# A change to a kernel

A Trainium2 kernel in raw Bass. Each change is traced through the code before it is run; then its result is given, and at the end why.

## The inputs

From the reference program:

~~~python
D_MODEL = 2048
BATCH = 1
SEQ = 128
DEPTH = 2
DEC_BATCH = 1
DEC_SEQ = 128
PAST_LEN = 128
GRID_W = 64
ROPE_THETA = 10000.0
Q_BLOCK = 128
EPS = 1e-6
HEAD_DIM = 128
N_EVEN = (DEPTH + 1) // 2
N_ODD = DEPTH // 2
DA_HEADS = 8
DA_SUB = HEAD_DIM // 2
GQ_HEADS = 8
GQ_KV_HEADS = 2
GQ_REP = GQ_HEADS // GQ_KV_HEADS
ML_HEADS = 8
ML_DK = 128
ML_DV = 128
ML_CHUNK = 64
ML_CONV = 3
MLA_HEADS = 8
MLA_Q_RANK = 512
MLA_KV_RANK = 256
MLA_NOPE = 128
MLA_ROPE = 64
MLA_V = 128
D_FF = 5632
FFN_CONV = 3
EVEN_WIDTHS = (DA_HEADS * HEAD_DIM, DA_HEADS * HEAD_DIM, DA_HEADS * HEAD_DIM,
               GQ_HEADS * HEAD_DIM, GQ_KV_HEADS * HEAD_DIM, GQ_KV_HEADS * HEAD_DIM)
ODD_WIDTHS = (ML_HEADS * ML_DK, ML_HEADS * ML_DK, ML_HEADS * ML_DV, ML_HEADS * ML_DV,
              4 * ML_HEADS, MLA_Q_RANK, MLA_KV_RANK, MLA_ROPE)
EVEN_IN = sum(EVEN_WIDTHS)
ODD_IN = sum(ODD_WIDTHS)
EVEN_MIX = DA_HEADS * HEAD_DIM + GQ_HEADS * HEAD_DIM
~~~

The reference program's inputs, by name, type and shape:

~~~text
x_prompt: float32 [1, 128, 2048]
x_sample: float32 [1, 128, 2048]
cache_da_k: float32 [1, 1, 8, 2, 128, 64]
cache_da_v: float32 [1, 1, 8, 128, 128]
cache_gq_k: float32 [1, 1, 2, 128, 128]
cache_gq_v: float32 [1, 1, 2, 128, 128]
cache_mla_ckv: float32 [1, 1, 128, 256]
cache_mla_kpe: float32 [1, 1, 128, 64]
state_ml_C: float32 [1, 1, 2, 8, 128, 128]
state_ml_n: float32 [1, 1, 2, 8, 128]
state_ml_m: float32 [1, 1, 2, 8]
c: float32 [1, 2048]
c_ctx: float32 [2048]
norm1_g: float32 [2, 2048]
norm2_g: float32 [2, 2048]
w_mod: float32 [2, 2048, 12288]
b_mod: float32 [2, 12288]
even_w_in: float32 [1, 2048, 4608]
even_w_out: float32 [1, 2048, 2048]
da_lambda: float32 [1, 4, 64]
da_subln_g: float32 [1, 128]
gq_q_norm_g: float32 [1, 128]
gq_k_norm_g: float32 [1, 128]
odd_w_in: float32 [1, 2048, 4960]
odd_w_out: float32 [1, 2048, 2048]
ml_conv_w: float32 [1, 3, 2048]
ml_conv_b: float32 [1, 2048]
ml_gate_b: float32 [1, 32]
ml_norm_g: float32 [1, 128]
mla_q_norm_g: float32 [1, 512]
mla_w_uq: float32 [1, 512, 1536]
mla_kv_norm_g: float32 [1, 256]
mla_w_ukv: float32 [1, 256, 2048]
ffn_w_up: float32 [2, 2048, 11264]
ffn_conv_w: float32 [2, 3, 11264]
ffn_conv_b: float32 [2, 11264]
ffn_w_down: float32 [2, 5632, 2048]
final_norm_g: float32 [2048]
~~~

## The kernel

This version passes the check below. Parts that the changes do not touch are left out, as marked.

~~~python
from contextlib import ExitStack
import concourse.bass as bass
import numpy as np
from concourse import mybir
F32 = mybir.dt.float32
F32R = mybir.dt.float32r
ALU = mybir.AluOpType
ACT = mybir.ActivationFunctionType
X_AXIS = mybir.AxisListType.X
P = 128
D = 2048
KD = D // P
T = 128
NT = 2 * T
DEPTH = 2
# ... lines 16 to 19 left out
SUB = 64
Q_RANK, KV_RANK = 512, 256
NOPE = 128
D_FF = 5632
# ... lines 24 to 28 left out
RAW = 8
SPLIT = 4
CHUNKS = 2
SLABW = 512
GROUP = SLABW // P
MOD_SLABS = KD // CHUNKS
BATCH = 4
LEAD_COLUMNS = 48
MOD_GROUPS = 6 * D // SLABW
# ... lines 38 to 47 left out
def constants():
    c = np.zeros((P, NCONST), np.float32)
    c[:, C_IDENT:C_IDENT + P] = np.eye(P)
    c[:, C_ONES:C_ONES + P] = 1.0
    t = np.arange(T)
    for width, rot, cos, sin in ((SUB, C_ROT_SUB, C_COS_SUB, C_SIN_SUB), (P, C_ROT_HD, C_COS_HD, C_SIN_HD)):
        quarter = width // 4
        inv = np.float32(10000.0) ** (-np.arange(quarter, dtype=np.float32) / quarter)
        for f in range(P):
            g = f % width
            axis, half, j = g // (2 * quarter), (g // quarter) % 2, g % quarter
            pos = (t // GRID_W if axis == 0 else t % GRID_W).astype(np.float32)
            angle = pos * inv[j]
            c[f, cos:cos + T] = np.cos(angle)
            c[f, sin:sin + T] = np.sin(angle)
# ... lines 63 to 66 left out
    c[:, C_MASK:C_MASK + T] = np.where(t[:, None] <= t[None, :], 0.0, MASKED)
    c[:, C_MASK + T:C_MASK + 2 * T] = np.where(t[:, None] >= t[None, :], 0.0, MASKED)
    for direction in range(2):
        for kind in range(2):
# ... lines 71 to 76 left out
PARAMS = (
    ("b_mod", DEPTH * 6 * KD), ("norm1_g", DEPTH * KD), ("norm2_g", DEPTH * KD), ("final_norm_g", KD),
    ("ffn_conv_w", DEPTH * 3 * 2 * KF), ("ffn_conv_b", DEPTH * 2 * KF), ("ml_conv_w", 3 * 2 * HEADS),
    ("ml_conv_b", 2 * HEADS), ("c_ctx", KD), ("c", KD), ("da_subln_g", 1), ("gq_q_norm_g", 1),
    ("gq_k_norm_g", 1), ("ml_norm_g", 1), ("mla_q_norm_g", Q_RANK // P), ("mla_kv_norm_g", KV_RANK // P),
)
ODD_TAIL = ((4 * D // 2, 416), (4 * D // 2 + 416, 448))
PCOL = {}
_at = 0
for _name, _rows in PARAMS:
    PCOL[_name] = _at
    _at += _rows
NPAR = _at
def slabs_of(w, starts, width=SLABW):
    rows = w.reshape(-1, CHUNKS, P, w.shape[1]).transpose(0, 2, 1, 3)
    return np.ascontiguousarray(np.stack([rows[:, :, :, n:n + width] for n in starts]))
def laid_out(given):
    def features_first(a):
        return np.ascontiguousarray(np.moveaxis(a, -1, 0))
    out = {"constants": constants()}
    out["params"] = np.ascontiguousarray(np.concatenate([given[n].reshape(-1, P) for n, _ in PARAMS]).T)
    tokens = np.concatenate([given["x_prompt"][0], given["x_sample"][0]])
    out["x"] = np.ascontiguousarray(tokens.T.reshape(KD, P, NT).transpose(1, 0, 2))
    out["da_lambda"] = given["da_lambda"]
    da_k = given["cache_da_k"][0, 0].transpose(1, 3, 0, 2).reshape(P, HEADS, T)
    gq_k = features_first(given["cache_gq_k"][0, 0]).reshape(P, KV_HEADS, T)
    out["k_cache"] = np.ascontiguousarray(np.concatenate([da_k, gq_k], axis=1))
    values = np.concatenate([given["cache_da_v"][0, 0], given["cache_gq_v"][0, 0]])
    out["v_cache"] = np.ascontiguousarray(values.transpose(1, 0, 2))
    out["ckv_cache"] = np.ascontiguousarray(given["cache_mla_ckv"][0, 0].T.reshape(2, P, T).transpose(1, 0, 2))
    out["kpe_cache"] = np.ascontiguousarray(given["cache_mla_kpe"][0, 0].T)
    state = np.concatenate([given["state_ml_C"][0, 0], given["state_ml_n"][0, 0][..., None]], axis=-1)
# ... lines 109 to 115 stand in the diff
    for n, (n0, width) in enumerate(ODD_TAIL):
        out[f"odd_w_tail{n}"] = slabs_of(given["odd_w_in"][0], [n0], width)[0]
    out["odd_w_out"] = slabs_of(given["odd_w_out"][0], range(0, D, SLABW))
    ups = [n + half for n in range(0, D_FF, SLABW) for half in (0, D_FF)]
    for l in range(DEPTH):
        out[f"ffn_w_up{l}"] = slabs_of(given["ffn_w_up"][l], ups)
        out[f"ffn_w_down{l}"] = slabs_of(given["ffn_w_down"][l], range(0, D, SLABW))
    out["mla_w_uq"] = slabs_of(given["mla_w_uq"][0], range(0, 4 * 384, 384), 384)
    out["mla_w_ukv"] = slabs_of(given["mla_w_ukv"][0], range(0, D, SLABW))
    return out
class Tally:
    def __init__(self, sem):
        self.sem, self.base = sem, 0
    def at(self, n):
# ... lines 130 to 135 left out
class Phase:
    def __init__(self, load, iters, groups, per_group, mods=0, iter0=0, by_halves=True, one_bank=False, after_one_bank=False):
        self.load, self.iters, self.groups, self.per_group, self.mods, self.iter0 = \
            load, iters, groups, per_group, mods, iter0
        self.one_bank, self.after_one_bank = one_bank, after_one_bank
        own = [("own", g, k) for g in range(groups) for k in range(per_group)]
        mod = [("mod", g, k) for g in range(mods) for k in range(MOD_SLABS)]
        self.paired = bool(own and mod)
        self.seq = [] if self.paired else own + mod
        for n in range(0, len(own) if self.paired else 0, BATCH):
            self.seq += own[n:n + BATCH] + mod[n:n + BATCH]
        self.slabs = len(self.seq)
        self.own_at = [s for s, slab in enumerate(self.seq) if slab[0] == "own"]
        self.mod_at = [s for s, slab in enumerate(self.seq) if slab[0] == "mod"]
        self.ends = [self.seq.index(("own", g, per_group - 1)) for g in range(groups)]
        self.mod_ends = [self.seq.index(("mod", j, MOD_SLABS - 1)) for j in range(mods)]
# ... lines 152 to 158 stand in the diff
    def mod_slab(self, i, m):
        return (self.mod0 + i * self.mods) * MOD_SLABS + m
    def used(self, i, s):
        if self.seq[s][0] == "own":
            return "own", self.own(i, self.own_at.index(s)) + 1
        return "mod", self.mod_slab(i, self.mod_at.index(s)) + 1
    def group(self, i, g):
        return self.group0 + i * self.groups + g
    def half(self, i, g):
        return self.half0 + i * self.groups + g
    def mod_group(self, i, j):
        return self.mod0 + i * self.mods + j
    def loads_of(self, slot):
        return (self.slabs - slot + RAW - 1) // RAW if self.slabs > slot else 0
    def mod_bank(self, j):
        return MOD_BANK if self.one_bank else MOD_BANK + j % 2
    def first_bank(self, g):
# ... lines 176 to 197 stand in the diff
        return
    body(0, True, False)
    if iters > 2:
        with eng.Fori(1, iters - 1) as i:
            body(i, False, False)
    body(iters - 1, False, True)
def over(ap, n):
    return ap.unsqueeze(len(ap.shape)).broadcast_to([*ap.shape, n])
def trunk(nc, ins, outs):
    ctx = ExitStack()
    with ctx:
        def sb(name, shape, dt=F32, scope=ctx):
            return scope.enter_context(nc.sbuf_tensor(name, shape, dt))
        def tally(name):
            return Tally(ctx.enter_context(nc.semaphore(name)))
        raw = sb("raw", [P, RAW, CHUNKS, SLABW])
        w_hi = sb("w_hi", [P, SPLIT, CHUNKS, SLABW], F32R)
        w_lo = sb("w_lo", [P, SPLIT, CHUNKS, SLABW], F32R)
        x = sb("x", [P, KD, NT])
        const = sb("const", [P, NCONST])
        par = sb("par", [P, NPAR])
        mod = sb("mod", [P, DEPTH, 6 * KD, 2])
        norm_gain = sb("norm_gain", [P, DEPTH, 2, KD, 2])
        cond = sb("cond", [P, KD, QUAD])
        mod_rows = sb("mod_rows", [P, 2, SLABW])
        mod_sums = sb("mod_sums", [P, GROUP, 2])
# ... lines 224 to 233 left out
        landed = [tally(f"landed{s}") for s in range(RAW)]
# ... lines 235 to 243 left out
        paired = tally("paired")
# ... lines 245 to 274 left out
        def slab_of(w, n, k):
            if isinstance(n, int):
                return w[n, k]
            return w[bass.ds(n, 1), k].rearrange("a p c n -> p (a c) n")
        def plain(w, first, groups_per_iter):
            def load(sp, slot, i, g, k):
                return sp.dma_start(raw[:, slot], slab_of(w, i * groups_per_iter + (g + first), k))
            return load
        def half_rows(w, first):
            def load(sp, slot, i, g, k):
                return sp.dma_start(raw[:, slot], slab_of(w, g, first + k))
            return load
        def odd_tail_load(sp, slot, i, g, k):
            return sp.dma_start(raw[:, slot, :, 0:ODD_TAIL[g][1]], ins[f"odd_w_tail{g}"][k])
        def uq_load(sp, slot, i, g, k):
            return sp.dma_start(raw[:, slot, :, 0:384], ins["mla_w_uq"][g, k])
        def ukv_load(sp, slot, i, g, k):
            return sp.dma_start(raw[:, slot], ins["mla_w_ukv"][2 * g + k, 0])
        KS = KD // CHUNKS
        ph = {
            "mod": Phase(None, 4, 0, 0, mods=2),
# ... lines 296 to 303 stand in the diff
            "uq": Phase(uq_load, 1, 4, Q_RANK // (P * CHUNKS), by_halves=False),
            "ukv": Phase(ukv_load, 1, 2, 2, by_halves=False),
            ("out_a", 1): Phase(half_rows(ins["odd_w_out"], 0), 1, 4, KS // 2),
            ("out_b", 1): Phase(half_rows(ins["odd_w_out"], KS // 2), 1, 4, KS // 2),
            ("up", 1): Phase(plain(ins["ffn_w_up1"], 0, 2), 11, 2, KS),
# ... lines 309 to 323 stand in the diff
            if what == "own":
                wait(sp, hi_done.sem, count)
                wait(sp, lo_done.sem, count)
            else:
                wait(sp, mod_used.sem, count)
# ... lines 329 to 350 stand in the diff
            return landed[slot].sem, 16 * (f.slot0[slot] + i * f.loads_of(slot) + s // RAW + 1)
        def split_hi(act, f, i, o):
            q, s = f.own(i, o), f.own_at[o]
            act.wait_ge(*slab_landed(f, i, s))
            wait(act, slab_used.sem, q - SPLIT + 1)
            act.activation(w_hi[:, o % SPLIT], raw[:, s % RAW], ACT.Copy).then_inc(hi_done.sem, 1)
        def split_lo(dve, f, i, o):
            q, s = f.own(i, o), f.own_at[o]
            dve.wait_ge(hi_done.sem, q + 1)
            wait(dve, slab_used.sem, q - SPLIT + 1)
            dve.tensor_tensor(w_lo[:, o % SPLIT], raw[:, s % RAW], w_hi[:, o % SPLIT].bitcast(F32),
                              ALU.subtract).then_inc(lo_done.sem, 1)
        def split_stream(eng, f, split, places, also=None, left=(), beside=None, held=None):
            owns = len(f.own_at)
            def body(i, first, last):
                for s, (kind, g, k) in enumerate(f.seq):
                    run_pieces(f, places, i, s, first, left)
                    if kind == "mod":
                        continue
                    if beside and first:
                        beside(eng, f.own_at.index(s))
                    ahead = f.own_at.index(s) + SPLIT
                    if ahead < owns:
                        due = f, i, ahead
                    elif not last:
                        due = f, i + 1, ahead - owns
                    else:
                        due = f.next, 0, ahead - owns
                    if held is not None and last and s == f.slabs - 1:
                        held.append(lambda due=due: split(eng, *due))
                    elif due[0] is not None:
                        split(eng, *due)
                        if also:
                            also(eng, *due)
            rolled(eng, f.iters, body)
            return left_over(f, places)
        def placed(f, pieces, mod_pieces):
            return [(end + d, piece, g)
                    for ends, all_ in ((f.ends, pieces), (f.mod_ends, mod_pieces))
                    for g, end in enumerate(ends) for d, piece in enumerate(all_) if piece is not None]
        def run_pieces(f, places, i, s, first, left=()):
            if first:
                for at, call in left:
                    if at == s or (s == f.slabs - 1 and at > s):
                        call()
            for at, piece, g in places:
                if at == s:
                    piece(i, g)
                elif at == s + f.slabs and not first:
                    piece(i - 1, g)
        def left_over(f, places):
            return [(s - f.slabs, lambda piece=piece, g=g: piece(f.iters - 1, g))
                    for s in range(f.slabs, 2 * f.slabs) for at, piece, g in places if at == s]
        def product_stream(pe, f, slab_products, left, beside=None, mod_steps=()):
            also = [lambda i, j, one=one: one(pe, f, i, j) for one in mod_steps] or [None]
            places = placed(f, [], [None, *also, lambda i, j: turn_mod(pe, f, i, j)])
            def body(i, first, last):
                for s, (kind, g, k) in enumerate(f.seq):
                    if kind == "mod":
                        pe.wait_ge(*slab_landed(f, i, s))
                        mod_products(pe, f, i, s, g, k).then_inc(mod_used.sem, 1)
                    else:
                        o = f.own_at.index(s)
                        pe.wait_ge(lo_done.sem, f.own(i, o) + 1)
# ... lines 415 to 423 left out
                    if beside and first and kind == "own":
                        beside(pe, o)
            rolled(pe, f.iters, body)
            return left_over(f, places)
        def mod_products(pe, f, i, s, j, k):
            if k == 0:
                wait(pe, mod_done.sem, f.mod_group(i, j) - (0 if f.one_bank or f.after_one_bank and j == 0 else 1))
            for c in range(CHUNKS):
                n = CHUNKS * k + c
                quad = QUAD * (n % QUADS)
                mm = pe.matmul(banks[quad:quad + QUAD, f.mod_bank(j), :], cond[:, n, :], raw[:, s % RAW, c, :],
                               start=n < QUADS, stop=n >= KD - QUADS)
            return mm
        def copy_mod_rows(act, f, i, j):
            n = f.mod_group(i, j)
            act.wait_ge(mod_used.sem, f.mod_slab(i, MOD_SLABS * j + MOD_SLABS - 1) + 1)
            wait(act, rows_turned.sem, n - 1)
            act.activation(mod_rows[:, j % 2, :], banks[:, f.mod_bank(j), :], ACT.Copy).then_inc(rows_out.sem, 1)
        def turn_mod(pe, f, i, j):
            n = f.mod_group(i, j)
            if f.mod0 == 0 and isinstance(i, int) and i == 0 and j == 0:
                pe.wait_ge(tokens_in.sem, 32)
            pe.wait_ge(rows_out.sem, n + 1)
            for t in range(GROUP):
                mm = pe.transpose(banks[:, f.mod_bank(j), P * t:P * t + P], mod_rows[:, j % 2, P * t:P * t + P], ident)
# ... lines 449 to 461 stand in the diff
        def tile_region(first_bank, t, rows=P):
            return banks[0:rows, first_bank + t // 2, NT * (t % 2):NT * (t % 2) + NT]
        def three_products(pe, made, hi, lo, x_hi, x_lo, start, stop, t):
            second = t % 2 == 1
            pe.matmul(made, hi, x_hi, start=start and not second, stop=False, skip_group_check=second)
            pe.matmul(made, hi, x_lo, start=False, stop=False, skip_group_check=second)
            return pe.matmul(made, lo, x_hi, start=False, stop=stop, skip_group_check=second)
        def tile_products(pe, slot, first_bank, moving, start, stop, out, more):
            def tile_chunk(t, c):
                cols = slice(P * t, P * t + P)
                return three_products(pe, tile_region(first_bank, t), w_hi[:, slot, c, cols], w_lo[:, slot, c, cols],
                                      moving[:, c, 0:NT], moving[:, c, NT:2 * NT], start and c == 0,
                                      stop and c == CHUNKS - 1, t)
            if stop:
                for t in range(GROUP):
                    for c in range(CHUNKS):
                        mm = tile_chunk(t, c)
                    if t == GROUP // 2 - 1:
                        mm.then_inc(half_ready.sem, 1)
                return mm
            for c in range(CHUNKS):
                if c and more:
                    more(pe)
                for t in range(GROUP):
                    if c == 0 and t == GROUP // 2:
                        wait(pe, summed.sem, out)
                    mm = tile_chunk(t, c)
            return mm
        def split_products(pe, f, operand, ready, left, beside=None, mod_steps=()):
            def one(i, o, g, k, out):
                more = ready(i, o)
                return tile_products(pe, o % SPLIT, f.first_bank(g), operand(o, k), k == 0, k == f.per_group - 1, out, more)
            return product_stream(pe, f, one, left, beside, mod_steps)
        with ExitStack() as scope:
            lam_rows = sb("lam_rows", [P, 4 * SUB], scope=scope)
            lam_prod = sb("lam_prod", [P, 2 * SUB], scope=scope)
            lam_sum = sb("lam_sum", [P, 2], scope=scope)
            first = ph[order[0]]
            with nc.Block() as block:
# ... lines 501 to 507 stand in the diff
                    act.dma_start(lam_rows[:], ins["da_lambda"].rearrange("a b c -> a (b c)")
                                  .broadcast_to([P, 4 * SUB])).then_inc(lam_in.sem, 16)
                    act.dma_start(x[:], ins["x"]).then_inc(tokens_in.sem, 16)
                    act.dma_start(m0[:], ins["m0"]).then_inc(state_in.sem, 16)
                    act.dma_start(gate_b[:], ins["gate_b"]).then_inc(state_in.sem, 16)
                    act.wait_ge(small_in.sem, 16)
                    act.wait_ge(dve_step.sem, 1)
                    act.activation(cond[:, :, 0:2], par[:, PCOL["c_ctx"]:PCOL["c_ctx"] + 2 * KD]
                                   .rearrange("p (s k) -> p k s", s=2), ACT.Silu).then_inc(act_step.sem, 1)
                    act.wait_ge(dve_step.sem, 3)
                    act.activation(lam_sum[:], lam_sum[:], ACT.Exp).then_inc(act_step.sem, 1)
                @block.vector
                def _(dve):
# ... lines 521 to 537 left out
        PARTS, LEAD = KD // CHUNKS, 3
        def inverse_norm():
# ... lines 540 to 553 left out
            def on_dve(dve):
                dve.wait_ge(norm_summed.sem, norm_summed.at(1))
                dve.tensor_scalar(rt[:].unsqueeze(2), banks[:, SUM_BANK, 0:4].rearrange("p (s n) -> p s n", s=2)[:, :, 0:1],
                                  1.0 / D, EPS, ALU.mult, ALU.add).then_inc(norm_mean.sem, 1)
# ... lines 558 to 564 left out
        def squares_over(passes=1):
            for t, n in ((resid, 8 * passes), (squared, 8), (paired, 7), (folded, 8)):
                t.advance(n)
        def norm_before(l, n, xs, h, spread=0, between=None):
            gains, gain = norm_gain[:, l, n], par[:, PCOL[f"norm{n + 1}_g"] + l * KD:PCOL[f"norm{n + 1}_g"] + (l + 1) * KD]
# ... lines 570 to 575 left out
            def modulate(act, b):
                act.wait_ge(normed.sem, normed.at(b + 1))
                for k in range(*spans[b]):
                    for st in range(2):
                        tile = h[:, k, T * st:T * st + T]
                        made = act.activation(tile, tile, ACT.Identity, bias=shifts[:, k, st:st + 1],
                                              scale=gains[:, k, st:st + 1])
                made.then_inc(modulated.sem, 1)
# ... lines 584 to 633 left out
        def project(phases, operands, act_pieces, dve_pieces, moving=(None, None, None, None), products=None,
                    before=None, beside=None, start=0, mod_beside=()):
            before = before or {}
            beside = beside or {}
            def steps(n, name):
                given = [b[name] for b in (before if n == start else {}, beside.get(n, {})) if name in b]
# ... lines 640 to 670 left out
            with nc.Block() as block:
# ... lines 672 to 681 left out
                def _(act):
                    left, held = [], []
                    hold = phases[-1].next is not None and phases[-1].seq[-1][0] == "own"
                    for n, f in enumerate(phases):
# ... lines 686 to 692 left out
                        left = split_stream(act, f, split_hi, placed(f, bound(act, f, act_pieces[n]),
# ... lines 694 to 696 left out
                                            held=held if hold and f is phases[-1] else None)
# ... lines 698 to 702 left out
                def _(dve):
                    left, held = [], []
                    hold = phases[-1].next is not None and phases[-1].seq[-1][0] == "own"
                    for n, f in enumerate(phases):
# ... lines 707 to 713 left out
                        left = split_stream(dve, f, split_lo, placed(f, bound(dve, f, dve_pieces[n]),
# ... lines 715 to 717 left out
                                            held=held if hold and f is phases[-1] else None)
# ... lines 719 to 723 left out
                def _(pe):
                    left = []
                    for n, f in enumerate(phases):
# ... lines 727 to 731 left out
                        own = products and products[n]
# ... lines 733 to 753 left out
        def copy_out(dst, order=None):
# ... lines 755 to 761 left out
        def square_half(act, sq, q, n, first=0, back=0):
# ... lines 763 to 765 left out
            act.activation(sq[:, 2 * n:2 * n + 2], x[:, GROUP * q + 2 * n:GROUP * q + 2 * n + 2], ACT.Square
                           ).then_inc(squared.sem, 1)
        def fold_half(dve, sq, q, n, back=0):
# ... lines 769 to 773 left out
            dve.tensor_tensor(a, a, b, ALU.add).then_inc(paired.sem, 1)
            dve.wait_ge(paired.sem, paired.at(2 * q + n - (7 if back else 0)))
            dve.wait_ge(folded.sem, folded.at(2 * q + n - back))
            dve.tensor_tensor(sums[:], sums[:], a, ALU.add).then_inc(folded.sem, 1)
        def residual_pieces(tb, sq, gate, first=0, last=True):
            def add_half(dve, f, i, g, n):
# ... lines 780 to 783 left out
                tiles = slice(GROUP * q + 2 * n, GROUP * q + 2 * n + 2)
                two = tb[:, 2 * n:2 * n + 2].rearrange("p t (s n) -> p t s n", s=2)
                made = banks[:, f.first_bank(g) + n, :].rearrange("p (t s n) -> p t s n", t=2, s=2)
                dve.tensor_tensor(two, made, over(gate[:, tiles, :], T), ALU.mult).then_inc(summed.sem, 1)
# ... lines 788 to 800 left out
            return ([square], [add, fold]) if last else ([], [add])
        def convolution(u, y, weight, bias, count, y_free):
# ... lines 803 to 808 left out
            def middle(act, f, i, g):
                act.wait_ge(summed.sem, 2 * f.group(i, g) + 2)
                y_free(act, f, i, g)
                for t in range(GROUP):
                    mid = act.activation(y[:, g % 2, t], u[:, t], ACT.Identity, bias=bias(f, i, g, t),
                                         scale=weight(f, i, g, 1, t))
                mid.then_inc(tap[0].sem, 1)
            def neighbour(which):
                to, frm = ((1, 0), None, (0, 1))[which]
                before, after = (tap[0], tap[1]) if which == 0 else (tap[1], tap[2])
                def piece(dve, f, i, g):
                    dve.wait_ge(before.sem, before.at(count(f, i, g) + 1))
                    for t in range(GROUP):
                        yt = y[:, g % 2, t].rearrange("p (s n) -> p s n", s=2)[:, :, to:to + T - 1]
                        ut = u[:, t].rearrange("p (s n) -> p s n", s=2)[:, :, frm:frm + T - 1]
                        added = dve.scalar_tensor_tensor(yt, ut, weight(f, i, g, which, t), yt, ALU.mult, ALU.add)
                    added.then_inc(after.sem, 1)
# ... lines 826 to 832 stand in the diff
                tb = sb(f"tb{l}", [P, GROUP, NT], scope=scope)
                sq = sb(f"sq{l}", [P, GROUP, NT], scope=scope)
                u = sb(f"u{l}", [P, GROUP, NT], scope=scope)
                y = sb(f"y{l}", [P, 2, GROUP, NT], scope=scope)
                conv_col = PCOL["ffn_conv_w"] + l * 3 * 2 * KF
                bias_col = PCOL["ffn_conv_b"] + l * 2 * KF
                def column(base):
                    return lambda f, i, g, t: par[:, tiles_at(base + g * KF + t + GROUP * (i + f.iter0), 1)]
                def weight(f, i, g, which, t):
                    return column(conv_col + which * 2 * KF)(f, i, g, t)
                def y_free(act, f, i, g):
                    wait(act, act_done.sem, act_done.at(i + f.iter0))
                def silu(act, f, i, g):
                    if g == 0:
                        act.wait_ge(tap[2].sem, tap[2].at(f.group(i, g) - ups[0].group0 + 1))
                        act.activation(y[:, 0], y[:, 0], ACT.Silu).then_inc(silu_done.sem, 1)
                def multiply(dve, f, i, g):
                    if g == 1:
                        dve.wait_ge(tap[2].sem, tap[2].at(f.group(i, g) - ups[0].group0 + 1))
                        dve.wait_ge(silu_done.sem, silu_done.at(i + f.iter0 + 1))
                        dve.tensor_tensor(acts[:, tiles_at(GROUP * (i + f.iter0), GROUP), :], y[:, 0], y[:, 1], ALU.mult
                                          ).then_inc(act_done.sem, 1)
                act_pieces, dve_pieces = convolution(u, y, weight, column(bias_col),
                                                     lambda f, i, g: f.group(i, g) - ups[0].group0, y_free)
                def chunk0(s):
                    return CHUNKS * (s % down.per_group)
                def slot_of(s):
                    return slice(CHUNKS * (s % SPLIT), CHUNKS * (s % SPLIT) + CHUNKS)
                def moving_hi(act, f, i, s):
                    if s < f.per_group and isinstance(i, int) and i == 0:
                        act.wait_ge(act_done.sem, act_done.at(chunk0(s) // GROUP + 1))
                    act.activation(xs[:, slot_of(s), 0:NT], acts[:, chunk0(s):chunk0(s) + CHUNKS], ACT.Copy
                                   ).then_inc(mov_hi.sem, 1)
                def moving_lo(dve, f, i, s):
                    dve.wait_ge(mov_hi.sem, mov_hi.at(i * f.slabs + s + 1))
                    dve.tensor_tensor(xs[:, slot_of(s), NT:2 * NT], acts[:, chunk0(s):chunk0(s) + CHUNKS],
                                      xs[:, slot_of(s), 0:NT].bitcast(F32), ALU.subtract).then_inc(mov_lo.sem, 1)
                iters = sum(f.iters for f in ups)
                act_resid, dve_resid = residual_pieces(tb, sq, mod[:, l, 5 * KD:6 * KD, :])
                project([*ups, down], [lambda s, k: xs[:, CHUNKS * k:CHUNKS * k + CHUNKS]] * len(ups)
                        + [lambda s, k: xs[:, slot_of(s)]],
                        [[*act_pieces, None, None, None, silu]] * len(ups) + [act_resid],
                        [[*dve_pieces, multiply]] * len(ups) + [dve_resid],
                        moving=(down, moving_hi, moving_lo,
                                lambda pe, f, i, s: pe.wait_ge(mov_lo.sem, mov_lo.at(i * f.slabs + s + 1))),
                        before=norm_before(l, 1, xs, acts[:, 0:KD]))
                for t in tap:
                    t.advance(2 * iters)
                for t in (silu_done, act_done):
                    t.advance(iters)
                mov_hi.advance(down.iters * down.slabs)
                mov_lo.advance(down.iters * down.slabs)
# ... lines 885 to 918 left out
        def even_layer(l):
            QA, KA, VA, QB, KB, VB = 0, 8, 16, 24, 32, 34
            VA_P, VB_P, VA_S, VB_S = 0, 8, 10, 18
            SCORE_BANK, TURN_BANK, MISC_BANK = 5, 6, 7
            fm, fe, fb, fa = (ph[k] for k in ("mod", "even_in", ("out_b", 0), ("out_a", 0)))
            IN_SLABS, OUT_SLABS = len(fe.own_at), len(fb.own_at)
            with ExitStack() as scope:
# ... lines 926 to 965 left out
                misc = sorted(misc + [(unit["value"], "value", u, None) for u, unit in enumerate(units)],
                              key=lambda m: m[0])
                assert len({m[0] for m in misc}) == len(misc)
                nth = {(kind, arg): n for n, (_, kind, arg, _) in enumerate(misc)}
                GQ = 2 * 3
                def group_in(eng, g):
                    eng.wait_ge(summed.sem, 2 * fe.group(0, g) + 2)
                def misc_ended(eng, kind, arg):
                    eng.wait_ge(misc_done.sem, misc_done.at(nth[kind, arg] + 1))
# ... lines 975 to 1030 left out
                def exponentials(act, u):
# ... lines 1032 to 1036 left out
                    for r in range(unit["rows"]):
                        made = act.activation(e[:, s, keys * r:keys * r + keys], banks[:, SCORE_BANK, keys * r:keys * r + keys],
                                              ACT.Exp, bias=neg[:, s, r:r + 1], scale=scale_of(unit),
                                              accum_out=total[:, s, r:r + 1])
                    made.then_inc(exped.sem, 1)
                def diagonals(dve, u):
# ... lines 1043 to 1051 left out
                    for r in range(rows):
                        made = dve.tensor_scalar(dg[:, s, r], ident, inv[:, s, r:r + 1], None, ALU.mult)
                    made.then_inc(diag_made.sem, 1)
# ... lines 1055 to 1074 left out
                def copy_weights(act, u):
                    act.wait_ge(w_turned.sem, w_turned.at(u + 1))
                    if units[u]["da"]:
                        before = u - 6 if u - GQ >= 6 else GQ - 1
                    else:
                        before = u - 3
                    if before >= 0:
                        act.wait_ge(misc_made.sem, misc_made.at(nth["value", before] + 1))
                    out = weights_of(u)
                    act.activation(out, banks[:, TURN_BANK, 0:out.shape[1]], ACT.Copy).then_inc(w_copied.sem, 1)
                def value_products(pe, u):
# ... lines 1086 to 1090 left out
                    for m in range(w.shape[1] // P):
                        j, c = divmod(m, chunks)
                        if not unit["da"]:
                            own, cached = turned[:, (VB_P, VB_S)[stream] + unit["g"]], kv_cache[:, 1, HEADS + unit["g"]]
                        else:
                            h = 4 * unit["half"] + (2 * unit["pair"] + j if stream == 0 else unit["head"])
                            own, cached = turned[:, (VA_P, VA_S)[stream] + h], kv_cache[:, 1, h]
# ... lines 1098 to 1190 left out
                def pe_steps(pe, o):
# ... lines 1192 to 1194 left out
                    for n, (at, kind, arg, group) in enumerate(misc):
# ... lines 1196 to 1201 left out
                        made = (turn_products(pe, arg) if kind == "turn" else rms_sums(pe, arg) if kind == "sums"
                                else rms_spread(pe, *arg) if kind == "spread" else rope_products(pe, *arg) if kind == "rope"
                                else value_products(pe, arg))
                        made.then_inc(misc_made.sem, 1)
# ... lines 1206 to 1208 left out
                def act_steps(act, o):
                    for n, (at, kind, arg, _) in enumerate(misc):
                        if at + 1 == o and kind in ("turn", "value"):
                            act.wait_ge(misc_made.sem, misc_made.at(n + 1))
                            made = copy_turned(act, arg) if kind == "turn" else copy_mixed(act, arg)
                            made.then_inc(misc_done.sem, 1)
# ... lines 1215 to 1225 left out
                def dve_steps(dve, o):
# ... lines 1227 to 1233 left out
                    for n, (at, kind, arg, _) in enumerate(misc):
                        if at + 1 == o and kind in ("sums", "spread", "rope"):
                            dve.wait_ge(misc_made.sem, misc_made.at(n + 1))
                            made = (rms_mean(dve, arg) if kind == "sums" else rms_scale(dve, *arg) if kind == "spread"
                                    else rope_add(dve, *arg))
                            made.then_inc(misc_done.sem, 1)
# ... lines 1240 to 1243 left out
                def mix_ready(eng, pair):
                    eng.wait_ge(slab_used.sem, fe.own(0, IN_SLABS))
# ... lines 1246 to 1270 left out
                def mix_split(pe, g, pair):
                    if g == 0:
                        pe.wait_ge(mix_lo.sem, mix_lo.at(MIX_ORDER.index(pair) + 1))
                def on_pool(pool):
# ... lines 1275 to 1277 left out
                    pool.dma_start(kv_cache[:, 0], ins["k_cache"]).then_inc(cache_in.sem, 16)
                    pool.dma_start(kv_cache[:, 1], ins["v_cache"]).then_inc(cache_in.sem, 16)
# ... lines 1280 to 1317 left out
                project([fm, fe, fb, fa],
# ... lines 1319 to 1322 left out
                        before=dict(norm, pool=on_pool, act_first=first_squares, dve_first=first_folds), start=1,
# ... lines 1324 to 1339 left out
        NEG_M, Z, A_, EM, WG = range(5)
        def mlstm(kq, prj, sc, turned, m_end, mix):
            R = 2 * HEADS
            with ExitStack() as scope:
# ... lines 1344 to 1350 left out
                with nc.Block() as block:
                    @block.sync
                    def _(sp):
                        sp.dma_start(c0[:], ins["state"]).then_inc(small_in.sem, 16)
# ... lines 1355 to 1378 left out
                with nc.Block() as block:
# ... lines 1380 to 1411 left out
                    def _(dve):
                        for j in range(8):
                            d, n0 = j // 4, (4 * j) % R
                            dve.wait_ge(E.sem, E.at(1 + j))
                            for m in range(4):
                                made = dve.scalar_tensor_tensor(
                                    ee[:, 4 * j + m], banks[:, j, T * m:T * m + T], turned[:, 4 + d, n0 + m:n0 + m + 1],
                                    const[:, C_MASK + T * d:C_MASK + T * d + T], ALU.add, ALU.add)
                            made.then_inc(V.sem, 1)
# ... lines 1421 to 1541 left out
        def latent_and_out(l, lat, mix):
            KEYS = 3 * T
            SCORE_BANK, TURN_BANK, MISC_BANK = 5, 6, 7
# ... lines 1545 to 1547 left out
            with ExitStack() as scope:
# ... lines 1549 to 1573 left out
                nth = {(kind, arg): n for n, (_, kind, arg) in enumerate(misc)}
                def uq_products(pe, f, i, s, g, k):
# ... lines 1576 to 1580 left out
                    for c in range(CHUNKS):
                        n = CHUNKS * k + c
                        for t in range(4):
                            made = tile_region(f.first_bank(g), t, NOPE if t < 2 else SUB)
# ... lines 1585 to 1618 left out
                def misc_ended(eng, kind, arg):
                    eng.wait_ge(misc_done.sem, misc_done.at(nth[kind, arg] + 1))
# ... lines 1621 to 1646 left out
                def exponentials(act, u):
# ... lines 1648 to 1652 left out
                    for r in range(unit["rows"]):
                        made = act.activation(e[:, s, keys * r:keys * r + keys], banks[:, SCORE_BANK, keys * r:keys * r + keys],
                                              ACT.Exp, bias=neg[:, s, r:r + 1], scale=SCALE, accum_out=total[:, s, r:r + 1])
                    made.then_inc(exped.sem, 1)
                def diagonals(dve, u):
# ... lines 1658 to 1662 left out
                    for r in range(rows):
                        made = dve.tensor_scalar(dg[:, s, r], ident, inv[:, s, r:r + 1], None, ALU.mult)
                    made.then_inc(diag_made.sem, 1)
# ... lines 1666 to 1676 left out
                def copy_weights(act, u):
                    act.wait_ge(w_turned.sem, w_turned.at(u + 1))
                    if u >= 2:
                        act.wait_ge(misc_made.sem, misc_made.at(nth["value", u - 2] + 1))
# ... lines 1681 to 1735 left out
                def pe_steps(pe, o):
# ... lines 1737 to 1739 left out
                    for n, (at, kind, arg) in enumerate(misc):
                        if at == o:
                            if n:
                                pe.wait_ge(misc_done.sem, misc_done.at(n))
                            made = rope_products(pe, arg) if kind == "rope" else value_products(pe, arg)
                            made.then_inc(misc_made.sem, 1)
# ... lines 1746 to 1776 left out
                def on_sp(sp):
                    sp.dma_start(cached[:], ins["ckv_cache"]).then_inc(small_in.sem, 16)
                    sp.dma_start(kp[:, NT:KEYS], ins["kpe_cache"]).then_inc(small_in.sem, 16)
# ... lines 1780 to 1801 left out
                project([fq, fkv, fa, fb],
# ... lines 1803 to 1806 left out
                        before=dict(sp=on_sp, pool=on_pool, act=on_act, dve=on_dve),
# ... lines 1808 to 1811 left out
        def odd_layer(l):
            with ExitStack() as outer:
                mix = sb("mix1", [P, 2 * HEADS, NT], scope=outer)
                with ExitStack() as scope:
                    lat = sb("lat", [P, 7, NT], scope=scope)
                    with ExitStack() as rec:
# ... lines 1818 to 1824 left out
                        with ExitStack() as inner:
# ... lines 1826 to 1918 left out
                            def gate_exponentials(act):
# ... lines 1920 to 1922 left out
                                act.activation(ex, ex, ACT.Ln, bias=1.0).then_inc(gate_exp.sem, 1)
                            def gate_weights(act):
                                act.wait_ge(gate_step.sem, gate_step.at(10))
                                for d in range(2):
                                    act.activation(ordered(A_, d), mm_[:, d], ACT.Exp, bias=m0[:, d:d + 1], scale=-1.0)
                                    act.activation(ordered(EM, d), ms[:, d], ACT.Exp, scale=-1.0)
                                    made = act.activation(ordered(WG, d), zz[:, d], ACT.Exp, bias=n_end[:, d:d + 1])
                                made.then_inc(gate_exp.sem, 1)
# ... lines 1931 to 1955 left out
                            def gate_scans(dve):
# ... lines 1957 to 1975 left out
                                for d in range(2):
                                    dve.tensor_scalar(ordered(NEG_M, d), mm_[:, d], -1.0, None, ALU.mult)
                                    made = dve.tensor_copy(ordered(Z, d), zz[:, d])
                                made.then_inc(gate_step.sem, 1)
# ... lines 1980 to 2021 left out
                            project([ft, fq, ph["odd_vo"]],
# ... lines 2023 to 2026 left out
                                    before=norm, beside={2: beside_vo})
# ... lines 2028 to 2034 left out
        with ExitStack() as scope:
# ... lines 2036 to 2038 left out
            with nc.Block() as block:
# ... lines 2040 to 2049 left out
                def _(dve):
                    sum_dve(dve)
                    for k in range(KD):
                        st = dve.scalar_tensor_tensor(y_out[:, k], x[:, k], par[:, g0 + k:g0 + k + 1],
# ... lines 2054 to 2059 left out
INPUTS = ("x_prompt", "x_sample", "cache_da_k", "cache_da_v", "cache_gq_k", "cache_gq_v", "cache_mla_ckv",
# ... lines 2061 to 2067 left out
def returned(r):
# ... lines 2069 to 2071 left out
    made = (y[0], y[1], da_k[None, None], r["new_da_v"].transpose(1, 0, 2)[None, None],
# ... lines 2073 to 2075 left out
    return tuple(np.ascontiguousarray(a) for a in made)
def kernel(**inputs):
# ... lines 2078 to 2080 left out
    arrays, ins, outs = {}, {}, {}
    given = {name: np.ascontiguousarray(inputs[name]) for name in INPUTS}
    for name, a in laid_out(given).items():
        arrays[f"in_{name}"] = a
        ins[name] = nc.dram_tensor(f"in_{name}", a.shape, mybir.dt.from_np(a.dtype), kind="ExternalInput").ap()
    for name, shape in OUTPUTS:
        outs[name] = nc.dram_tensor(f"out_{name}", shape, F32, kind="ExternalOutput").ap()
# ... lines 2088 to 2090 left out
~~~

## The check

Each version is built for the chip and then run in the instruction-level simulator with its race detector on. The run must end, and the outputs must be finite and agree with the reference within bounds. A version can fail by a data race, a semaphore race, a deadlock, NaN or inf, wrong values, a read of memory that it has not written, or a refusal by the build. The simulator fills memory that was never written with NaN and refuses most reads of bytes that still belong to an earlier tile.

## Change 1, to the kernel above

~~~diff
--- before.py
+++ after.py
@@ -109,7 +109,7 @@
     out["state"] = np.ascontiguousarray(state.reshape(2 * HEADS, P, P + 1).transpose(1, 0, 2))
     out["m0"] = np.concatenate([np.zeros((HEADS, 2), np.float32), given["state_ml_m"][0, 0].T])
     out["gate_b"] = given["ml_gate_b"].reshape(4 * HEADS, 1)
-    out["w_mod"] = np.stack([slabs_of(w, range(0, 6 * D, SLABW)) for w in given["w_mod"]])
+    out["w_mod"] = np.concatenate([slabs_of(w, range(0, 6 * D, SLABW)) for w in given["w_mod"]])
     out["even_w_in"] = slabs_of(given["even_w_in"][0], [SLABW * g for g in EVEN_ORDER])
     out["even_w_out"] = slabs_of(given["even_w_out"][0], range(0, D, SLABW))
     out["odd_w_in"] = slabs_of(given["odd_w_in"][0], range(0, 8 * SLABW, SLABW))
@@ -152,7 +152,7 @@
         self.by_halves = by_halves
         self.own0 = self.group0 = self.mod0 = self.half0 = 0
         self.slot0 = [0] * RAW
-        self.before = [("own", 0)] * RAW
+        self.loads = {}
         self.next = None
     def own(self, i, o):
         return self.own0 + i * len(self.own_at) + o
@@ -176,22 +176,50 @@
         return 2 * ((self.group0 + g) % 2)
 def plan(phases):
     own = group = mod = half = 0
-    held, last = [0] * RAW, [("own", 0)] * RAW
+    held = [0] * RAW
     for n, ph in enumerate(phases):
         ph.own0, ph.group0, ph.mod0, ph.half0 = own, group, mod, half
-        ph.slot0, ph.before = list(held), list(last)
+        ph.slot0 = list(held)
         assert ph.iters == 1 or ph.groups % 2 == 0
         for slot in range(RAW):
-            k = ph.loads_of(slot)
-            held[slot] += k * ph.iters
-            if k:
-                last[slot] = ph.used(ph.iters - 1, slot + RAW * (k - 1))
+            held[slot] += ph.loads_of(slot) * ph.iters
         own += ph.iters * len(ph.own_at)
         group += ph.iters * ph.groups
         mod += ph.iters * ph.mods
         half += ph.iters * ph.groups if ph.by_halves else 0
         ph.next = phases[n + 1] if n + 1 < len(phases) else None
     assert mod == DEPTH * MOD_GROUPS
+def load_order(phases):
+    line = [(f, i, s) for f in phases for i in range(f.iters) for s in range(f.slabs)]
+    split_at, holds, due = [], [None] * RAW, []
+    for at, (f, i, s) in enumerate(line):
+        held = holds[s % RAW]
+        if held is None:
+            freed, after = -1, ("own", 0)
+        else:
+            kind, nth, where = held
+            if kind == "mod":
+                freed = where
+            else:
+                freed = split_at[nth - SPLIT] if nth >= SPLIT else -1
+            after = kind, nth + 1
+        due.append((freed, at, f, i, s, after))
+        kind = f.seq[s][0]
+        if kind == "own":
+            holds[s % RAW] = "own", f.own(i, f.own_at.index(s)), at
+            split_at.append(at)
+        else:
+            holds[s % RAW] = "mod", f.mod_slab(i, f.mod_at.index(s)), at
+    due.sort(key=lambda load: load[:2])
+    first = [(f, i, s, after) for freed, at, f, i, s, after in due if freed < 0]
+    for freed, at, f, i, s, after in due:
+        if freed >= 0:
+            g, n, _ = line[freed]
+            g.loads.setdefault(n, []).append((f, i, s, after))
+    for f in phases:
+        made = [[(g is f, m - n if g is f else m, s) for g, m, s, _ in f.loads.get(n, [])] for n in range(f.iters)]
+        assert all(a == made[1] for a in made[2:-1])
+    return first
 def rolled(eng, iters, body):
     if iters == 1:
         body(0, True, True)
@@ -296,8 +324,7 @@
             "even_in": Phase(plain(ins["even_w_in"], 0, 9), 1, 9, KS, mods=8, one_bank=True),
             ("out_b", 0): Phase(half_rows(ins["even_w_out"], KS // 2), 1, 4, KS // 2, mods=2, one_bank=True),
             ("out_a", 0): Phase(half_rows(ins["even_w_out"], 0), 1, 4, KS // 2, mods=2, after_one_bank=True),
-            ("up", 0): Phase(plain(ins["ffn_w_up0"], 0, 2), 2, 2, KS, mods=2),
-            ("up_end", 0): Phase(plain(ins["ffn_w_up0"], 4, 2), 9, 2, KS, mods=2, iter0=2),
+            ("up", 0): Phase(plain(ins["ffn_w_up0"], 0, 2), 11, 2, KS, mods=2),
             "odd_qk": Phase(plain(ins["odd_w_in"], 0, 2), 2, 2, KS, mods=2),
             "odd_vo": Phase(plain(ins["odd_w_in"], 4, 4), 1, 4, KS, mods=2),
             "odd_tail": Phase(odd_tail_load, 1, 2, KS, by_halves=False),
@@ -309,15 +336,12 @@
         }
         for l in range(DEPTH):
             ph["down", l] = Phase(plain(ins[f"ffn_w_down{l}"], 0, 2), 2, 2, KF // CHUNKS)
-        order = ["mod", "even_in", ("out_b", 0), ("out_a", 0), ("up", 0), ("up_end", 0), ("down", 0),
+        order = ["mod", "even_in", ("out_b", 0), ("out_a", 0), ("up", 0), ("down", 0),
                  "odd_tail", "odd_qk", "odd_vo", "uq", "ukv", ("out_a", 1), ("out_b", 1), ("up", 1), ("down", 1)]
         plan([ph[k] for k in order])
-        def mod_columns(f, i, j):
-            l = f.mod0 // MOD_GROUPS
-            return l, GROUP * (f.mod_group(i, j) - l * MOD_GROUPS)
+        first_loads = load_order([ph[k] for k in order])
         def mod_load(sp, f, slot, i, j, k):
-            l = f.mod0 // MOD_GROUPS
-            return sp.dma_start(raw[:, slot], slab_of(ins["w_mod"][l], f.mod_group(i, j) - l * MOD_GROUPS, k))
+            return sp.dma_start(raw[:, slot], slab_of(ins["w_mod"], f.mod_group(i, j), k))
         def load_slab(sp, f, i, s, in_slot_before):
             slot = s % RAW
             what, count = in_slot_before
@@ -329,22 +353,21 @@
             kind, g, k = f.seq[s]
             dma = f.load(sp, slot, i, g, k) if kind == "own" else mod_load(sp, f, slot, i, g, k)
             dma.then_inc(landed[slot].sem, 16)
-        def sp_first(sp, f):
-            if f is not None:
-                for s in range(min(RAW, f.slabs)):
-                    load_slab(sp, f, 0, s, f.before[s])
+        def held_before(f, i, s):
+            if s >= RAW:
+                return f.used(i, s - RAW)
+            return f.used(i - 1, s + RAW * (f.loads_of(s) - 1))
+        def sp_first(sp):
+            for f, i, s, after in first_loads:
+                load_slab(sp, f, i, s, after)
         def sp_stream(sp, f):
-            def earlier(s):
-                return s - RAW + 0.5 if f.paired and f.seq[s % f.slabs][0] == "own" and s + BATCH < 2 * f.mods * MOD_SLABS else s
             def body(i, first, last):
-                for s in sorted(range(RAW, f.slabs if last else f.slabs + RAW), key=earlier):
-                    if s < f.slabs:
-                        load_slab(sp, f, i, s, f.used(i, s - RAW))
+                n = 0 if first else f.iters - 1 if last else 1
+                for g, m, s, after in f.loads.get(n, []):
+                    if g is f and not first and not last:
+                        load_slab(sp, f, i + (m - n), s, held_before(f, i + (m - n), s))
                     else:
-                        newest = s - f.slabs + RAW * (f.loads_of(s - f.slabs) - 1)
-                        load_slab(sp, f, i + 1, s - f.slabs, f.used(i, newest))
-                if last:
-                    sp_first(sp, f.next)
+                        load_slab(sp, g, m, s, after)
             rolled(sp, f.iters, body)
         def slab_landed(f, i, s):
             slot = s % RAW
@@ -449,13 +472,14 @@
             mm.then_inc(rows_turned.sem, 1)
         def add_mod_bias(dve, f, i, j):
             dve.wait_ge(rows_turned.sem, f.mod_group(i, j) + 1)
-            l, tile = mod_columns(f, i, j)
-            bias = par[:, PCOL["b_mod"] + l * 6 * KD:PCOL["b_mod"] + (l + 1) * 6 * KD]
+            tile = GROUP * f.mod_group(i, j)
+            bias = par[:, PCOL["b_mod"]:PCOL["b_mod"] + DEPTH * 6 * KD]
+            columns = mod.rearrange("p l t c -> p (l t) c")
             quads = banks[:, f.mod_bank(j), :].rearrange("p (t q s) -> p t s q", t=GROUP, q=QUADS)
             wait(dve, mod_done.sem, f.mod_group(i, j))
             dve.tensor_reduce(mod_sums[:], quads[:, :, 0:2], X_AXIS, ALU.add).then_inc(mod_summed.sem, 1)
             dve.wait_ge(mod_summed.sem, f.mod_group(i, j) + 1)
-            dve.tensor_tensor(mod[:, l, tiles_at(tile, GROUP), :], mod_sums[:],
+            dve.tensor_tensor(columns[:, tiles_at(tile, GROUP), :], mod_sums[:],
                               over(bias[:, tiles_at(tile, GROUP)], 2), ALU.add).then_inc(mod_done.sem, 1)
         def tiles_at(n, k):
             return slice(n, n + k) if isinstance(n, int) else bass.ds(n, k)
@@ -501,7 +525,7 @@
                 @block.sync
                 def _(sp):
                     sp.dma_start(par[:], ins["params"]).then_inc(small_in.sem, 16)
-                    sp_first(sp, first)
+                    sp_first(sp)
                 @block.scalar
                 def _(act):
                     act.dma_start(const[:], ins["constants"]).then_inc(tokens_in.sem, 16)
@@ -826,7 +850,7 @@
                 return piece
             return [take, None, middle], [None, None, None, neighbour(0), None, neighbour(2)]
         def ffn(l):
-            ups, down = [ph[k, l] for k in ("up", "up_end") if (k, l) in ph], ph["down", l]
+            ups, down = [ph["up", l]], ph["down", l]
             with ExitStack() as scope:
                 acts = sb(f"acts{l}", [P, KF, NT], scope=scope)
                 xs = sb(f"xs_ffn{l}", [P, KD, 2 * NT], F32R, scope)
~~~

### Trace

1. Hunks in order.
 - `w_mod` becomes a concatenation (DRAM layout).
 - `Phase.before` becomes `Phase.loads`.
 - `plan` no longer tracks `last`. The new `load_order` decides the issue order of all slab DMAs into `raw`.
 - `("up", 0)` and `("up_end", 0)` merge into one phase of 11 iterations.
 - `mod_columns` is dropped, and `mod_load` indexes `w_mod` by global group.
 - `sp_first` and `sp_stream` replay the computed order. They touch `raw`, `landed[0..7]`, `hi_done`, `lo_done` and `mod_used`.
 - `add_mod_bias` writes `mod` through a flattened view.
 - The prologue calls `sp_first(sp)`, and `ffn` uses a single up phase.

2. `w_mod` layout. `slabs_of` gives [24, 8, 128, 2, 512] for each layer, because MOD_GROUPS = 12288/512 = 24 and MOD_SLABS = 16/2 = 8. Concatenated, this is [48, 8, 128, 2, 512]. `slab_of(ins["w_mod"], f.mod_group(i, j), k)` takes group 0..47 and slab k. Old layer l, group n - 24l is new row n, so the addresses match.

3. Does the merge keep the group totals? The phases give mod 8, even_in 8, out_b 2, out_a 2, up 11*2 = 22, odd_qk 4 and odd_vo 2. That is 48, which satisfies `assert mod == DEPTH * MOD_GROUPS`. The up phase covers groups 20..41, crossing layers at 24.

4. Does the flat view cross correctly? Group 24 gives tile 96. `mod` is [P, 2, 96, 2], so tile 96 of `(l t)` is layer 1, tile 0. The bias columns are `DEPTH * 6 * KD` = 192 in the same order. The view is contiguous, and both SBUF operands keep their dtype. Whether the handle `mod` itself offers `rearrange` is not printed; that is no ground for a finding.

5. Weights of the merged up phase. `plain(ins["ffn_w_up0"], 0, 2)` reads group 2i + g. Trip 0 reads 0 and 1, trip 5 reads 10 and 11, and trip 10 reads 20 and 21, out of 22 groups. `iter0` is 0, so `GROUP * (i + f.iter0)` reaches 40..43 in the last trip, inside KF = 44.

6. Does the periodicity assertion in `load_order` hold?
 - Phase mod has 16 slabs per trip, and a mod slab at position p frees the load at p + 8. Trip 1 frees loads 24..39 and trip 2 frees 40..55, the same relative list.
 - Up 0 has 32 slabs per trip. Own position p frees p + 16 and mod position p frees p + 8, uniform for trips 1..9.
 - Up 1 has only own slabs, and p frees p + 12, uniform for trips 1..9.
 - Phases of two trips compare nothing. The assertion does not fire.

7. Now the start of `line`. `order[0]` is "mod": `Phase(None, 4, 0, 0, mods=2)` has 16 slabs and 4 trips, positions 0..63, all mod. Positions 0..7 find `held is None`, so `freed` is -1. Position 8 finds mod slab 0 at `where` 0, so `freed` is 0, and so on. Position 64 (slot 0) finds the mod slab of position 56, so `freed` is 56.

8. even_in begins at position 64 with `own0` = 0. Its sequence is built by `own[n:n + BATCH] + mod[n:n + BATCH]`: s = 0..3 are own 0..3, s = 4..7 mod, s = 8..11 own 4..7. At position 64, `holds[0]` becomes ("own", 0, 64). At position 72 (s = 8, slot 0) `held` is that entry, with kind "own" and nth 0. The line run is `freed = split_at[nth - SPLIT] if nth >= SPLIT else -1`, which gives -1, with `after` = ("own", 1). Positions 73, 74 and 75 likewise get -1, with after ("own", 2), ("own", 3) and ("own", 4).

9. Does anything keep those four out of the first list? `due.sort(key=lambda load: load[:2])` puts (-1, 72)..(-1, 75) right behind (-1, 7). `first` takes every entry with `freed < 0`. So `first_loads` has twelve entries: mod slabs 0..7, then even_in s = 8, 9, 10 and 11. Here 64 mod slabs stand in front.

10. Replay on the sync queue. The prologue runs `sp_first(sp)`. Eight loads go out, with `after` = ("own", 0). The ninth call is `load_slab(sp, even_in, 0, 8, ("own", 1))`, which executes `wait(sp, hi_done.sem, count)` with count 1. The body of `wait` is left out, but its uses pass a count to reach, and `hi_done` starts with no increment.

11. Who can raise `hi_done` to 1? The printed increment is in `split_hi`, after `act.wait_ge(*slab_landed(f, i, s))`. For own 0 the slot is 0 and `slot0[0]` is 4 trips * 2 loads = 8, so the threshold is 16*(8 + 0 + 0 + 1) = 144. Only one load into slot 0 has been issued, so `landed[0]` can reach 16. The loads at positions 8, 16, ..., 64 have `freed` 0, 8, ..., 56, so `sp_stream` of phase "mod" issues them, on the same sync queue behind the waiting instruction.

12. The cycle: sync waits for `hi_done` >= 1; own 0's split waits for `landed[0]` >= 144; that needs the load of position 64, which follows the wait in sync's program. The prologue's printed scalar instructions split nothing. Even without a barrier between blocks the cycle remains, so the unseen splitting lines cannot break it.

13. Did the old code avoid this? Old `sp_first(sp, first)` loaded only `min(RAW, f.slabs)` = 8 slabs of phase "mod", all with `("own", 0)`. The four extra loads come from this change.

14. Remaining place: `held_before` in middle trips. In up 0, s = 0 at trip 2 uses `used(1, 0 + 8*(4 - 1))` = slab 24 of trip 1, which is what slot 0 held. That closes.

15. Weighing. The bias view, weight indexing and periodicity close. The first-loads list contains four loads whose wait depends on loads queued behind them. The wait is met in the first block on every schedule, before any output is formed or any slot is overwritten early. A hang is forecast; the small remainder is for a build objection to the flattened `mod` view.

Verdict before the run: it deadlocks (chance of passing: 4 in 100).

### Result

The version deadlocked.

~~~text
DeadlockException: Deadlock detected!
simulate(): machine quiescent with 5 timeline(s) still parked — deadlock:
  Core 0: PL waits for SP, SP waits for ACT, ACT waits for PL.
  The program has branches, so an instruction said to be still to come may never run.
  Core 0: PL is stuck at I-108 (EventSemaphore): barrier_Pool_Activation_PE_DVE_SP_gather (Sem96) is 3 and must be >= 4. SP I-105 (Drain, just before kernel.py:344) would add 1, but comes 9 instructions after I-62, where SP is stuck; 40 more instructions would add to it.
  Core 0: SP is stuck at I-62 (EventSemaphore, just before kernel.py:309): hi_done (Sem108) is 0 and must be >= 1. ACT I-924 (Activation, kernel.py:379) would add 1, but comes 40 instructions after I-100, where ACT is stuck; 499 more instructions would add to it.
  Core 0: ACT is stuck at I-100 (EventSemaphore, just before kernel.py:790): barrier_Pool_Activation_PE_DVE_SP_release (Sem97) is 0 and must be >= 1. PL I-109 (EventSemaphore, just before kernel.py:1300) would add 4, but comes 1 instruction after I-108, where PL is stuck; 10 more instructions would add to it.
  Core 0: PE is stuck at I-102 (EventSemaphore, just before kernel.py:457): barrier_Pool_Activation_PE_DVE_SP_release (Sem97) is 0 and must be >= 1. PL I-109 (EventSemaphore, just before kernel.py:1300) would add 4, but comes 1 instruction after I-108, where PL is stuck; 10 more instructions would add to it.
  ... the rest is left out
~~~

## Trying a fix

Steps 8 to 12 found it: SP I-62 waits for hi_done >= 1, count 0, on the ninth prologue load. ACT I-924, which would add 1, lies behind the barrier. The -1 must become the place just before the first own slab, position 63 here.

~~~diff
--- before.py
+++ after.py
@@ -202,5 +202,5 @@
                 freed = where
             else:
-                freed = split_at[nth - SPLIT] if nth >= SPLIT else -1
+                freed = split_at[max(nth - SPLIT, 0)] - (nth < SPLIT)
             after = kind, nth + 1
         due.append((freed, at, f, i, s, after))
~~~

With `split_at[0]` = 64, positions 72 to 75 get `freed` 63 and sort behind load 71. The prologue keeps eight loads, and even_in then loads s = 8..11, 16..19, 12..15, the order of the old code. A line that began with own slabs would still give -1. The periodicity assertion compares only trip 2 of phase "mod", which is unchanged. A second fault in the merged up phase or in a later early load remains possible, but the printed waits close. Chance of passing: 86 in 100.

The patched version passed the check.

The run confirms that this one expression cured the deadlock (not run on a chip). The change stays whole; only the four premature places in the prologue go, and their slots were still occupied. "must become" is too strong: by the printed waits, a place that sorts behind load 67 and ahead of load 80, the next into slot 0, would do as well (not run). Positions 72 to 75 go out in the last trip of phase "mod", not in even_in. The assertion also compares trips 2 to 9 of both up phases. The lines that place the splits of own 0 to 3 on their queues are left out, so it is the run, and not the printed code alone, that shows the four waits being met.

## Why change 1 failed

A queue cannot wait for work that its own later instructions feed. The code decides this: `sp_first` and `sp_stream` issue on one sync queue in program order. Before the change, the `min(RAW, f.slabs)` bound in `sp_first` kept the prologue to eight loads, one for each slot, so loads 72 to 75 came behind loads 64 to 67, whose slabs they replace. The hang page of the Trainium skill names an unsatisfiable set of semaphore waits as a cause of kernel hangs, so a chip would hang too (not run).

The trace in hindsight. The forecast of a deadlock was right. Steps 8 and 9 decided it, and steps 10 to 12 followed it to the wait; these hold. The message's cycle runs through the block barrier, and step 12's cycle without a barrier also follows from the printed lines (not run). Step 10 rested on the left-out body of `wait`, which the message settles. Step 4's doubt about `rearrange` on `mod` is settled: the program was built and simulated, and the patched version passed with that view in place.

To carry over. When a change computes the issue order of loads and uses a default for "no earlier event", place each item that takes the default in the whole sequence. Then check that no load feeding its wait comes later on the same queue.
